# A change to a kernel

A Trainium2 kernel in raw Bass. Each change is traced through the code before it is run; then its result is given, and at the end why.

## The inputs

From the reference program:

~~~python
D_MODEL = 2048
BATCH = 1
SEQ = 512
DEPTH = 1
DEC_BATCH = 8
DEC_SEQ = 4
PAST_LEN = 2048
PAGE_SIZE = 128
D_MIX = D_MODEL
N_GROUPS = 4
D_GROUP = D_MIX // N_GROUPS
HEAD_DIM = 64
N_HEADS_FOX = D_GROUP // HEAD_DIM
N_HEADS_SB = D_GROUP // HEAD_DIM
POOL_WINDOWS = (2, 4, 8, 16)
POOL_MAX = max(POOL_WINDOWS)
POOL_CH = D_GROUP // len(POOL_WINDOWS)
CONV_W = 4
LRU_BLOCKS = 8
LRU_BLOCK_DIM = D_GROUP // LRU_BLOCKS
LRU_C = 8.0
D_FF = 4 * D_MODEL
D_IN = 9 * D_GROUP + N_HEADS_FOX
QBLOCK = 128
FORGET_BIAS = 2.0
EPS = 1e-6
kernel_name = 'hybrid_pool_rglru_fox_stickbreak_step'
~~~

The reference program's inputs, by name, type and shape:

~~~text
x_prompt: float32 [1, 512, 2048]
x_sample: float32 [8, 4, 2048]
cache_fox_kv: float32 [1, 160, 128, 2, 8, 64]
cache_fox_logf: float32 [1, 160, 128, 8]
cache_sb_kv: float32 [1, 160, 128, 2, 8, 64]
state_pool: float32 [1, 8, 15, 512]
state_conv: float32 [1, 8, 3, 512]
state_lru: float32 [1, 8, 512]
page_table: int32 [8, 16]
norm1_g: float32 [1, 2048]
w_in: float32 [1, 2048, 4616]
pool_w: float32 [1, 4, 128, 128]
pool_scale: float32 [1, 512]
conv_w: float32 [1, 4, 512]
conv_b: float32 [1, 512]
lru_wa: float32 [1, 8, 64, 64]
lru_ba: float32 [1, 512]
lru_wx: float32 [1, 8, 64, 64]
lru_bx: float32 [1, 512]
lru_lambda: float32 [1, 512]
fox_bf: float32 [1, 8]
fox_q_g: float32 [1, 64]
fox_k_g: float32 [1, 64]
out_g: float32 [1, 2048]
w_out: float32 [1, 2048, 2048]
norm2_g: float32 [1, 2048]
w_up: float32 [1, 2048, 8192]
w_down: float32 [1, 8192, 2048]
~~~

## The kernel

This version passes the check below. Parts that the changes do not touch are left out, as marked.

~~~python
from contextlib import ExitStack
import numpy as np
import concourse.bass as bass
from concourse import mybir
F32 = mybir.dt.float32
F32R = mybir.dt.float32r
I32 = mybir.dt.int32
ALU = mybir.AluOpType
ACT = mybir.ActivationFunctionType
AX_X = mybir.AxisListType.X
P = 128
D_MODEL, D_GROUP, D_FF = 2048, 512, 8192
SEQ, DEC_BATCH, DEC_SEQ = 512, 8, 4
NEW = DEC_BATCH * DEC_SEQ
TOK = SEQ + NEW
HALF = TOK // 2
# ... lines 17 to 19 left out
PAGE, PAST = 128, 2048
PAGES = PAST // PAGE
POOL_PAGES = 160
HEADS, HEAD_DIM = 8, 64
PAIRS = HEADS // 2
KEYS = PAST + NEW
KT = D_MODEL // P
GT = D_GROUP // P
ROWS = 32
POOL_MAX, CONV_W = 16, 4
# ... lines 30 to 37 left out
UP_UNITS, DOWN_UNITS, ROW_PAIRS = 32, 48, 8
UNITS_MLP = UP_UNITS + DOWN_UNITS
HID_SLOTS, RING, RAW = 7, 4, 6
# ... lines 41 to 48 left out
def window(s):
    return OPENS[s], OPENS[s + ROW_PAIRS]
HID_LOADS = window(DOWN_UNITS - 1)[1]
FIRST_TILES = window(0)[1]
def user_of(i):
# ... lines 54 to 65 stand in the diff
        return D_MODEL // 256
    k0, k1 = window(v - UP_UNITS)
    return k1 - k0
U_POOL, X_LRU, G_LRU, FQ, FK, FV, SQ, SK, SV = range(9)
Y_POOL, Y_LRU, Y_SB, Y_FOX = U_POOL, X_LRU, SQ, FQ
# ... lines 71 to 78 left out
for _name, _n in _W:
    PARAM[_name] = _at
    _at += _n
# ... lines 82 to 85 left out
for _name, _n in _K:
    CONST[_name] = _at
    _at += _n
# ... lines 89 to 92 left out
for _name, _n in _D:
    DCONST[_name] = _at
    _at += _n
N_DCONST = _at
def build_step(nc, xT, w_forget, weights, w_early, params, consts, dconsts, pool_w, lru_w, state_pool,
# ... lines 98 to 101 left out
    BASE = 16512
    A_CONST = BASE
    A_RAW = A_CONST + 8192 + 4096 + 2176
    A_PROJ = A_RAW + 6 * CHUNK * 4
# ... lines 106 to 108 left out
    def at(name, shape, dt, offset):
        return nc.alloc_sbuf_tensor_at(name, shape, dt, offset=offset)
    class Region:
        def __init__(self, start, end):
            self.next, self.end = start, end
        def take(self, name, shape, dt=F32):
# ... lines 115 to 117 left out
            assert self.next <= self.end, (name, self.next, self.end)
# ... lines 119 to 129 left out
    r.end += 4096
# ... lines 131 to 215 left out
    HALF_K = KT // 2
    A_N2 = A_PROJ + 8 * SLOT
    A_RES = A_PROJ + 4 * SLOT
    A_LINES = A_N2 + 8192
    A_XOP0 = A_LINES + 3 * HALF * 4
    XOP = 2 * HALF_K * HALF * 4
    A_UP_RAW = A_XOP0 + 2 * XOP
    A_UP_SUM = A_UP_RAW + RAW * 4096
    A_RING = BASE + XOP
    A_XOP6 = A_RING + 3 * 8192
    A_XOP = [A_XOP0, A_XOP0 + XOP, A_PROJ, A_PROJ + XOP, BASE, A_RES, A_XOP6]
# ... lines 227 to 232 stand in the diff
    A_SLOT = [A_RING, A_RING + 8192, A_RING + 2 * 8192, A_N2]
    ring = [at(f"ring{i}", [P, 2, 1024], F32R, A_SLOT[i]) for i in range(RING)]
    lines = at("lines", [P, 3, HALF], F32, A_LINES)
    hid_out = at("hid_out", [P, 7, 2, HALF], F32R, A_HID)
    hid_h, hid_f = hid_out[:, :, 0], hid_out[:, :, 1].bitcast(F32)
    ends_b = at("ends_b", [P, 2, HALF], F32, A_HID + 14 * HALF * 4)
    ends_a = at("ends_a", [P, 2, HALF], F32, A_XOP6 + XOP)
    HID = 14 * HALF * 4
    hid_in = [at(f"hid_in{o}", [P, n, HID_SLOTS, 2, HALF], F32R, a)
              for o, n, a in ((P1, 2, A_XOP0), (P6, 2, A_PROJ), (P7, 1, BASE), (P4, 1, A_RES), (P3, 1, A_XOP6))]
    IN_AT = {P1: (0, 0), P2: (0, 1), P6: (1, 0), P5: (1, 1), P7: (2, 0), P4: (3, 0), P3: (4, 0)}
    DOWN_AT = [A_UP_RAW + 3072 * i for i in range(RAW)] + [A_RING + 3072 * i for i in (6, 7)]
    down_raw = [at(f"down_raw{i}", [P, 768], F32, DOWN_AT[x]) for i, x in enumerate((5, 0, 3, 4, 6, 7, 1, 2))]
    down_sum = [at(f"down_sum{i}", [P, 768], F32, A_UP_RAW + 3072 * (RAW + i)) for i in range(2)]
    down_ring = [at(f"down_ring{i}", [P, 2, 768], F32R, (A_RING + 6144 * i) if i < RING - 1 else A_N2) for i in range(RING)]
# ... lines 248 to 252 left out
    bank = ctx.enter_context(nc.psum_tensor("bank", [P, 8, 512], F32))
# ... lines 254 to 356 left out
    f_max = sem("f_max")
    f_exp = sem("f_exp")
    f_prob, s_prob = sem("f_prob"), sem("s_prob")
    s_ln = sem("s_ln")
    s_diff = sem("s_diff")
    f_pt, s_pt = sem("f_pt"), sem("s_pt")
    f_ptsb, s_ptsb = sem("f_ptsb"), sem("s_ptsb")
    f_av, s_av = sem("f_av"), sem("s_av")
# ... lines 365 to 400 left out
    class After:
        def __init__(self, s, left):
            self.s, self.left = s, left
        def at(self, n):
            return self.s, self.left + n
    xr_in = [After(s, n) for s, n in zip(wo_loaded + v_first, (16 * KT // 2, 16 * KT // 2, 64, 64))]
    part_in = [After(s, n) for s, n in ((small_in, 5 * 16), (table_in, 16), (signs_in, 16), (early_outs, 4 * 16))]
    raw_in = [After(s, n) for s, n in zip(x_loaded + k_loaded[:2] + w_piece_in[:2], 4 * [16] + 2 * [1024] + 2 * [16])]
# ... lines 409 to 417 stand in the diff
    hid_high, hid_ready = After(d_total, 8), After(d_max, 8)
    a_joined, b_joined = After(d_own, 16), After(d_prob, 16)
    n_outs = [0]
    class Own:
# ... lines 422 to 427 left out
        def wait(self, n=None):
# ... lines 429 to 438 left out
    def high_part(act, c0, i=0, step=0):
# ... lines 440 to 444 left out
        nc.scalar.activation(w_hi[c0 % 2][:], w_raw[c0 % 2][:], ACT.Copy).then_inc(w_high, 1)
# ... lines 446 to 453 left out
    def low_part(dve, c0, i=0, step=0):
        dve.wait_ge(w_high, c0 + 1 + step * i)
        nc.vector.tensor_tensor(w_lo[c0 % 2][:], w_raw[c0 % 2][:], w_hi[c0 % 2][:].bitcast(F32),
                                ALU.subtract).then_inc(w_low, 1)
    def products(base, hi, lo, row, begin, end):
        spans = [(0, 0, SPAN), (1, SPAN, SPAN), (2, 2 * SPAN, 2 * THIRD)]
        def high():
            for b, t, n in spans:
                ins = nc.tensor.matmul(bank[:, base + b, 0:n], hi, row[:, t:t + n], start=begin, stop=end)
            return ins
        def low():
            for b, t, _ in spans[:2]:
                ins = nc.tensor.matmul(bank[:, base + b, 0:HALF], lo, row[:, t:t + HALF], start=False, stop=False)
            return ins
        if begin:
# ... lines 469 to 474 left out
    def y_products(base, hi, lo, row, begin, end):
        for w, part_, first in ((hi, 0, begin), (hi, 1, False), (lo, 0, False)):
            for h in range(2):
                t = TOK * part_ + HALF * h
                ins = nc.tensor.matmul(bank[:, base + h, 0:HALF], w, row[:, t:t + HALF], start=first,
                                       stop=(end and w is lo))
# ... lines 481 to 533 left out
    def copy_extra(act, out, n, done, rows=P):
# ... lines 535 to 537 left out
        nc.scalar.activation(out[:, :, EXTRA:], halves(bank[0:rows, b + 2, 0:2 * THIRD]), ACT.Copy).then_inc(extra, 1)
    def sum_tile(dve, out, n, per=0, i=0, rows=P):
        b = tile_of(n)
        dve.wait_ge(extra, n + 1 + per * i)
        nc.vector.tensor_tensor(out, out, bank[0:rows, b:b + 2, 0:HALF], ALU.add).then_inc(evac, 1)
    def gained_low(row, src, gain, s):
# ... lines 544 to 546 left out
        nc.vector.scalar_tensor_tensor(out=low_b(row), in0=x[:, :, EXTRA:], scalar=gain, in1=hi[:, :, EXTRA:],
                                       op0=ALU.mult, op1=ALU.subtract).then_inc(s, 1)
    def square_tile(act, src, t, tmp, k0, t0):
        if t >= t0 + 2:
            act.wait_ge(summed, k0 + t - 1)
        elif t0 > 0:
            act.wait_ge(y_low, k0 + t - 1)
        nc.scalar.activation(tmp[t % 2][:], src, ACT.Square).then_inc(squares, 1)
# ... lines 555 to 564 left out
    def group_norm_act(act, own):
        act.wait_ge(d_comb, 2 * DEC_BATCH)
        root(act, own, group_root(0)[:], J_Y, GT)
        for t in range(2 * GT):
# ... lines 569 to 572 left out
            nc.scalar.activation(y_row(t)[:, 0:TOK], n2_tmp[t % 2][:], ACT.Copy).then_inc(y_high, 1)
    def sum_square(dve, t, tmp, total, k0, t0):
        dve.wait_ge(squares, k0 + t + 1)
        if t == t0:
            nc.vector.tensor_copy(total[:], tmp[t % 2][:]).then_inc(summed, 1)
        else:
            dve.wait_ge(summed, k0 + t)
            nc.vector.tensor_tensor(total[:], total[:], tmp[t % 2][:], ALU.add).then_inc(summed, 1)
    def group_norm_dve(dve, early_copy):
        def low(t):
            dve.wait_ge(y_high, t + 1)
            row = y_row(t)
            nc.vector.tensor_tensor(row[:, TOK:], n2_tmp[t % 2][:], row[:, 0:TOK].bitcast(F32), ALU.subtract).then_inc(y_low, 1)
# ... lines 586 to 597 left out
    def sum_channels(pe, src, j):
        if j > J_Y + 1:
            pe.wait_ge(rstd, j)
        for h in range(2):
            ins = nc.tensor.matmul(sums_at(j)[:, h], ones, src[:, h * HALF:h * HALF + HALF], start=True, stop=True)
# ... lines 603 to 619 left out
    for _c in range(C_OUT):
        _g, _s = lru_step(_c)
        for _use, _on in ((("x", _g), _s == 1), (("pool", POOL_AT.get(_c)), _c in POOL_AT),
# ... lines 623 to 629 left out
    def piece_slot(v, block_):
        m = 4 * v + block_
        if v < UP_UNITS:
            return m % RAW, 16 * (m // RAW + 1)
        i = m % 8
        before = len(range(i, 4 * UP_UNITS, RAW)) if i < RAW else 0
        return i, 16 * (before + (v - UP_UNITS) // 2 + 1)
    def raw(v, block_):
        i, _ = piece_slot(v, block_)
        return (up_raw if v < UP_UNITS else down_raw)[i][:, 0:P * depth(v)]
    def sums(v, i):
# ... lines 641 to 653 stand in the diff
    def _(sp):
        pages = []
        def load_keys(u):
            b, x = divmod(u, 2)
            if x == 0:
# ... lines 659 to 680 left out
        for c in range(2, C_OUT):
# ... lines 682 to 702 left out
            if c == 24:
                sp.wait_ge(new_lf, 1)
                sp.wait_ge(lf_rows, 1)
                for b in range(DEC_BATCH):
                    r0 = ROWS * (b % 4) + ROWS - HEADS
                    k0 = 4 * PAGE + DEC_SEQ * b
                    sp.dma_start(decay[r0:r0 + HEADS, b // 4, k0:k0 + DEC_SEQ],
# ... lines 710 to 731 left out
        def store_part(i):
            if i in STORED:
                n = STORED.index(i)
# ... lines 735 to 759 left out
        for s in range(X_SLOTS):
            sp.wait_ge(xh_stored[s], 16 * ((STORED.index(LATE[0]) - 1 - s) // X_SLOTS + 1))
# ... lines 762 to 790 left out
        before = {0: (LAST_UP + 1, LAST_UP + 2), 1: (LAST_UP + 4,), 2: (LAST_UP,), 3: (LAST_UP + 1,),
                  6: (LAST_UP + 4, LAST_UP + 5), 7: (LAST_UP + 5, LAST_UP)}
        for v in range(UNITS_MLP):
            for b in (A11, A12, A21, A22) if v < UP_UNITS else (A21, A22, A11, A12) if v < UP_UNITS + 2 else (A11, A21, A12, A22):
                m = 4 * v + b
                i, _ = piece_slot(v, b)
# ... lines 797 to 801 left out
                elif v >= UP_UNITS:
                    sp.wait_ge(*product_done.at(AT[UP_UNITS - 1, P4] + 1))
                elif m >= RAW:
                    sp.wait_ge(*freed(m - RAW))
                if v < UP_UNITS:
                    src = w_up[v, b]
                else:
                    k0, k1 = window(v - UP_UNITS)
                    src = w_down[(v - UP_UNITS) % ROW_PAIRS, b][:, P * k0:P * k1]
                sp.dma_start(raw(v, b), src).then_inc(raw_in[i].s, 16)
# ... lines 812 to 818 left out
    def _(pool):
# ... lines 820 to 836 left out
        for g in range(GT):
# ... lines 838 to 867 left out
            nc.gpsimd.tensor_tensor(d[:], d[:], u, ALU.subtract).then_inc(pool_diff, 1)
# ... lines 869 to 918 left out
        def load_first(o):
            r, a = IN_AT[o]
            pool.wait_ge(*product_done.at(AT[LAST, o] + 1))
# ... lines 922 to 924 left out
        def load_part(i, r):
            last = REGIONS[r][-1]
            if i < HID_SLOTS:
                pool.wait_ge(*product_done.at(AT[LAST, last] + 1))
            else:
                pool.wait_ge(*product_done.at(AT[UP_UNITS + user_of(i - HID_SLOTS), last] + 1))
# ... lines 931 to 938 left out
        def add_rows(j):
            pool.wait_ge(res_stored[0], 16 * 7)
            pool.wait_ge(res_stored[1], 16)
            pool.wait_ge(*combined.at(2 * (UP_UNITS + j) + 2))
# ... lines 943 to 969 left out
    def _(act):
        own = Own(act, act_own)
        def f(out, in_, func, **kw):
            return nc.scalar.activation(out, in_, func, **kw)
        act.wait_ge(par_in, 16)
        act.sem_inc(w_high, 1)
        for q in range(4):
            act.wait_ge(piece_loaded(q), 16)
            f(w_hi[1][:, piece(q)], w_raw[1][:, piece(q)], ACT.Copy).then_inc(piece_high(q)[0], 1)
            act.wait_ge(x_loaded[q], 16)
            for t in range(4 * q, 4 * q + 4):
                f(high_of(x_act[:, t]), halves(x_in[:, t]), ACT.Copy, scale=pcol("norm1", t)).then_inc(a_high, 1)
        def gate_copy():
            act.wait_ge(gate_mm, 1)
            f(halves(gate_rows), spare, ACT.Copy).then_inc(gate_parts, 1)
# ... lines 985 to 1027 left out
        def pool_out(g):
            act.wait_ge(src_out, 32)
            act.wait_ge(spare_mm, SPARE["pool", g] + 1)
            f(halves(proj[:, Y_POOL, g]), spare, ACT.Copy, scale=pcol("pool_scale", g)).then_inc(spare_read, 1)
# ... lines 1032 to 1099 left out
        def v_store(n):
            act.wait_ge(v_turned, n + 1)
            x, tt = divmod(n, 5)
            if tt < 4:
                f(v_tok[x][:, tt], bank[:, turn_bank(n)], ACT.Copy).then_inc(v_stored, 1)
            else:
                act.wait_ge(c_ready, x + 1)
                f(v_new[x][0:NEW], bank[0:NEW, turn_bank(n)], ACT.Copy).then_inc(v_stored, 1)
# ... lines 1108 to 1111 left out
        f(c_prompt[0:HEADS], pc[0:HEADS], ACT.Copy).then_inc(v_stored, 1)
# ... lines 1113 to 1123 left out
        def prompt_exp(i):
            n = (i % 4 + 1) * P
            act.wait_ge(f_max, i + 1)
            if i >= 2:
                act.wait_ge(f_pt, i - 1)
            f(pf[i % 2][:, 0:n], bank[:, 0, 0:n], ACT.Exp, bias=stat[:, i % 2, 0:1],
              accum_out=stat[:, i % 2, 1:2]).then_inc(f_exp, 1)
        def prompt_turned(k):
            n = (k % 4 + 1) * P
            act.wait_ge(s_pt, k + 1)
            if k >= 1:
                act.wait_ge(s_av, k)
            f(pts[:, 0:n], bank[:, 2, 0:n], ACT.Copy).then_inc(s_ptsb, 1)
        def prompt_weights(i):
# ... lines 1138 to 1141 left out
            f(ps[i % 2][:, 0:n], pa[i % 2][:, 0:n], ACT.Exp).then_inc(s_prob, 1)
        def prompt_out(k):
            h, q = divmod(k, 4)
            o = HEAD_DIM * ((h + 1) % 2)
            act.wait_ge(s_av, k + 1)
# ... lines 1147 to 1166 left out
        def seq_turned(u):
# ... lines 1168 to 1172 left out
            own.then(f(pt_t[:], bank[:, 5].rearrange("p (j r) -> p j r", j=4), ACT.Copy))
            f(pt_new[0:NEW], bank[0:NEW, 6, 2 * P:3 * P], ACT.Copy).then_inc(d_ptsb, 1)
# ... lines 1175 to 1215 left out
        for i in range(UNITS - 1):
# ... lines 1217 to 1235 left out
            for n in {UNITS - 4: (0, 1), UNITS - 3: (2, 3), UNITS - 2: (4,)}.get(i, ()):
                early_square(n)
        last_units()
        end_stage(act, 1)
        group_norm_act(act, own)
        def op_high_part(n):
# ... lines 1242 to 1249 stand in the diff
            f(part_of(n, 0), factor(v, o), ACT.Copy).then_inc(op_high.s, 1)
        for t in range(KT):
            c = C_OUT + t // 2
            if t % 2 == 0 and c + 1 < C_MLP:
                high_part(act, c + 1)
            if t == KT - 2:
                act.wait_ge(w_low, C_MLP)
                act.wait_ge(strips, 4 * (C_MLP - 1))
                for n in range(RING - 1):
                    op_high_part(n)
            act.wait_ge(added, t + 1)
            square_tile(act, x_res[:, t], t, n2_tmp, K_2, 0)
        root(act, own, n2_tmp[3][:], J_2, KT)
# ... lines 1263 to 1296 stand in the diff
        def hidden_high(v):
            act.wait_ge(*hid_mixed.at(v + 1))
            f(hid_h, hid_f, ACT.Copy).then_inc(hid_high.s, 1)
        for n, (v, o) in enumerate(RUN):
            if o == P1:
                copy_line(v, n, ROOT_LINE)
            if o == P6:
                copy_line(v, n, MID_LINE)
            if o == P7:
                copy_line(v, n, TOP_LINE)
            if n + RING < len(RUN):
# ... lines 1308 to 1313 stand in the diff
                first_squares(v)
                second_squares(v)
            if o == P6 and 1 <= v <= UP_UNITS:
                hidden_high(v - 1)
    @block.vector
    def _(dve):
# ... lines 1320 to 1328 left out
        for q in range(4):
            dve.wait_ge(*piece_high(q))
            v.tensor_tensor(w_lo[1][:, piece(q)], w_raw[1][:, piece(q)], w_hi[1][:, piece(q)].bitcast(F32), ALU.subtract
# ... lines 1332 to 1335 left out
        def input_sums(first, end):
            for q in range(first, end):
# ... lines 1338 to 1340 left out
                v.tensor_tensor(x_sq[:, 0:4], x_sq[:, 0:4], x_sq[:, 4 * q:4 * q + 4], ALU.add).then_inc(x_folds, 1)
            for n in (2, 1) if end == 4 else ():
                dve.wait_ge(x_folds, 5 - n)
                v.tensor_tensor(x_sq[:, 0:n], x_sq[:, 0:n], x_sq[:, n:2 * n], ALU.add).then_inc(x_folds, 1)
# ... lines 1345 to 1349 left out
        def channel_vectors():
# ... lines 1351 to 1355 left out
            own.then(v.tensor_tensor(derived[:, 8:12], derived[:, 8:12], derived[:, 16:20], ALU.add))
# ... lines 1357 to 1360 left out
        def forget_sum():
            low = sq_tmp[0:HEADS]
            dve.wait_ge(scaled, 1)
            own.then(v.tensor_scalar(low, logit[:], par[0:HEADS, PARAM["fox_b"]:PARAM["fox_b"] + 1], 0.0,
                                     ALU.add, ALU.min))
            own.wait()
            dve.wait_ge(lf_ln, 1)
            v.tensor_tensor(logit[:], low, rs_tmp[0:HEADS], ALU.subtract).then_inc(new_lf, 1)
        def decay_sums():
            dve.wait_ge(lf_rows, 1)
            dve.wait_ge(decay_in, 16 * 8)
            for g in range(2):
                v.tensor_tensor_scan(decay[:, g], ones[:, 0:1].to_broadcast([P, 4 * PAGE + NEW]), decay[:, g], 0.0,
                                     ALU.mult, ALU.add).then_inc(decay_sum, 1)
        def decay_rows():
# ... lines 1376 to 1378 left out
            for g in range(2):
                v.tensor_scalar(decay[:, g], decay[:, g], dstat[:, 16 + g:17 + g], -1.0, ALU.add, ALU.mult
# ... lines 1381 to 1383 left out
        def convolve(g):
# ... lines 1385 to 1398 left out
            own.then(v.tensor_scalar(y, x[:, 0:SEQ], tap(PRE), pcol("conv_b", g), ALU.mult, ALU.add))
            own.then(v.tensor_scalar(ys, ext_conv[:, g, :, PRE:], tap(PRE), pcol("conv_b", g), ALU.mult, ALU.add))
            for back in range(1, CONV_W):
                own.wait()
                a = v.scalar_tensor_tensor(out=y[:, back:], in0=x[:, 0:SEQ - back], scalar=tap(PRE - back),
                                           in1=y[:, back:], op0=ALU.mult, op1=ALU.add)
# ... lines 1405 to 1412 left out
        def gate_bounds(g):
            for n, (name, e) in enumerate((("a", lr), ("x", li))):
                dve.wait_ge(spare_read, SPARE[name, g] + 1)
                v.tensor_scalar(e[:], e[:], 1e38, 1.0, ALU.min, ALU.add).then_inc(gates_in, 1)
# ... lines 1417 to 1537 left out
        def pad_queries(x):
            for h in range(2):
                o = HEAD_DIM * h
                for a in range(PAIRS):
                    src = proj[o:o + HEAD_DIM, (FQ, SQ)[x], a, SEQ:].rearrange("p (b t) -> p b t", b=DEC_BATCH)
                    r0 = 8 * a + DEC_SEQ * h
                    v.tensor_copy(q_pad[x][o:o + HEAD_DIM, :, a, r0:r0 + DEC_SEQ], src).then_inc(q_padded, 1)
# ... lines 1545 to 1547 left out
        v.tensor_tensor_scan(pc[0:HEADS], ones[0:HEADS, 0:1].to_broadcast([HEADS, SEQ]), logit[:, 0:SEQ], 0.0,
                             ALU.mult, ALU.subtract).then_inc(c_ready, 1)
# ... lines 1550 to 1552 left out
        v.tensor_tensor(c_prompt[HEAD_DIM:], pc[0:HEADS], c_prompt[0:HEADS].bitcast(F32), ALU.subtract).then_inc(c_ready, 1)
        dve.wait_ge(kv_stored, 16 * 3)
        def prompt_max(i):
            n = (i % 4 + 1) * P
            dve.wait_ge(f_score, i + 1)
            v.tensor_reduce(stat[:, i % 2, 0:1], bank[:, 0, 0:n], AX_X, ALU.max, negate=True).then_inc(f_max, 1)
        def prompt_turned(k):
            n = (k % 4 + 1) * P
            dve.wait_ge(f_pt, k + 1)
            if k >= 1:
                dve.wait_ge(f_av, k)
            v.tensor_copy(ptf[:, 0:n], bank[:, 2, 0:n]).then_inc(f_ptsb, 1)
        def prompt_out(k):
            h, q = divmod(k, 4)
            o = HEAD_DIM * (h % 2)
            dve.wait_ge(f_av, k + 1)
            v.tensor_copy(proj[o:o + HEAD_DIM, Y_FOX, h // 2, P * q:P * q + P], bank[o:o + HEAD_DIM, 3, 0:P]
                          ).then_inc(f_y, 1)
        def prompt_sums(i):
# ... lines 1572 to 1579 left out
            v.tensor_tensor(a, z, pc[:, 0:n], ALU.subtract).then_inc(s_diff, 1)
        def prompt_prob(i):
            n = (i % 4 + 1) * P
            dve.wait_ge(f_exp, i + 1)
            own.then(v.reciprocal(stat[:, i % 2, 2:3], stat[:, i % 2, 1:2]))
            own.wait()
            v.tensor_scalar(pf[i % 2][:, 0:n], pf[i % 2][:, 0:n], stat[:, i % 2, 2:3], None, ALU.mult
                            ).then_inc(f_prob, 1)
# ... lines 1588 to 1598 left out
        def seq_sums(u):
# ... lines 1600 to 1609 left out
            v.tensor_tensor(d_p[:, SEQ:], bank[:, 5, 0:NEW], d_r[:, SEQ:], ALU.subtract).then_inc(d_diff, 1)
# ... lines 1611 to 1641 left out
        def early_copy(i):
            t = EARLY_TILES[i // 2]
            if i in STORED:
                n = STORED.index(i)
# ... lines 1646 to 1652 left out
        def part_add(n):
# ... lines 1654 to 1658 left out
            v.tensor_tensor(s, s, y_tmp[:, 0:TOK - DEC_SEQ], ALU.add).then_inc(y_part_sum, 1)
        def new_add(g):
            dve.wait_ge(y_part_sq, 7 + g)
            v.tensor_reduce(y_total[:, g, TOK - DEC_SEQ:], y_new[:, g], AX_X, ALU.add).then_inc(y_part_sum, 1)
        def last_add(g):
            dve.wait_ge(y_part_sq, 9 + g)
            dve.wait_ge(y_part_sum, 6)
            v.tensor_tensor(y_total[:, g], y_total[:, g], n2_tmp[g][:], ALU.add).then_inc(y_part_sum, 1)
# ... lines 1667 to 1715 left out
        def add_to_x(t):
            dve.wait_ge(strips, 4 * (C_OUT + t // 2) + 2 * (t % 2) + 2)
            b = tile_of(T_OUT + t)
            v.tensor_tensor(halves(x_res[:, t]), halves(x_res[:, t]), bank[:, b:b + 2, 0:HALF], ALU.add).then_inc(added, 1)
        def norm_parts(t):
            sum_square(dve, t, n2_tmp, n2_tmp[2], K_2, 0)
        def join(t):
# ... lines 1723 to 1725 left out
            v.tensor_tensor(x_res[:, t], x_res[:, t], x_part[:, t], ALU.add).then_inc(x_joined, 1)
        def op_low_part(n):
            u, o = RUN[n]
            dve.wait_ge(*op_high.at(n + 1))
            v.tensor_tensor(part_of(n, 1), factor(u, o), part_of(n, 0).bitcast(F32), ALU.subtract).then_inc(op_low.s, 1)
        def raw_here(u, b):
# ... lines 1732 to 1744 stand in the diff
            v.tensor_tensor(sums(u, 1), sums(u, 0), raw(u, A11), ALU.subtract).then_inc(s2_made.s, 1)
        def sum_3(u):
            dve.wait_ge(*s1_made.at(u + 1))
            raw_here(u, A11)
            v.tensor_tensor(raw(u, A21), raw(u, A11), raw(u, A21), ALU.subtract).then_inc(s3_made.s, 1)
        def sum_4(u):
            dve.wait_ge(*op_low.at(AT[u, P6] + 1))
            raw_here(u, A12)
            dve.wait_ge(*s2_made.at(u + 1))
            v.tensor_tensor(sums(u, 1), raw(u, A12), sums(u, 1), ALU.subtract).then_inc(s4_made.s, 1)
        for t in range(KT):
            if t == 0:
                for i in LATE:
                    slot = STORED.index(i)
# ... lines 1759 to 1768 stand in the diff
            join(t)
            dve.wait_ge(x_joined, t + 1)
            add_to_x(t)
            if t >= 1:
                norm_parts(t - 1)
        norm_parts(KT - 1)
        dve.wait_ge(rstd, J_2 + 1)
        def normed_row(t):
            dve.wait_ge(*((res_stored[0], 16 * 7) if t < KT - 2 else (res_stored[1], 16)))
            v.scalar_tensor_tensor(out=x_res[:, t], in0=x_res[:, t], scalar=pcol("norm2", t), in1=n2_tmp[3][:],
# ... lines 1779 to 1805 stand in the diff
            s = u - UP_UNITS
            if 1 <= u < UP_UNITS:
                dve.wait_ge(*a_squared.at(u))
            elif s == ROW_PAIRS:
                dve.wait_ge(*a_squared.at(UP_UNITS))
# ... lines 1811 to 1814 left out
            out = rows[s][:, 0:4:3] if 0 <= s < ROW_PAIRS else ends_a[:]
            v.tensor_tensor(out, lines[:, ROOT_LINE:TOP_LINE + 1:2], banks(u, 0), ALU.add
                            ).then_inc(combined.s, 1)
        def second_ends(u):
            dve.wait_ge(*product_done.at(AT[u, P3] + 1))
# ... lines 1820 to 1828 left out
            out = rows[s][:, 1:3] if 0 <= s < ROW_PAIRS else ends_b[:]
            v.tensor_tensor(out, lines[:, MID_LINE:TOP_LINE + 1], banks(u, 1), ALU.add).then_inc(combined.s, 1)
        def mix_hidden(u):
            dve.wait_ge(*a_squared.at(u + 1))
            dve.wait_ge(*b_squared.at(2 * u + 2))
            v.tensor_tensor(hid_f[:, P5], ends_b[:, 0], hid_f[:, P1], ALU.subtract).then_inc(hid_first.s, 1)
            v.tensor_tensor(hid_f[:, P7], hid_f[:, P3], ends_b[:, 0], ALU.subtract).then_inc(hid_first.s, 1)
            dve.wait_ge(*hid_first.at(2 * u + 1))
            v.tensor_tensor(hid_f[:, P6], hid_f[:, P3], hid_f[:, P5], ALU.subtract).then_inc(hid_second.s, 1)
            dve.wait_ge(*hid_second.at(u + 1))
            v.tensor_tensor(hid_f[:, P4], hid_f[:, P2], hid_f[:, P6], ALU.subtract).then_inc(hid_mixed.s, 1)
        def hidden_low(u):
            dve.wait_ge(*hid_high.at(u + 1))
            v.tensor_tensor(hid_f, hid_f, hid_h.bitcast(F32), ALU.subtract).then_inc(hid_ready.s, 1)
        def join_a(u):
# ... lines 1844 to 1849 left out
            dve.wait_ge(*combined.at(2 * u + 1))
            v.tensor_tensor(rows[j][:, 0:4:3], rows[j][:, 0:4:3], ends_a[:], ALU.add).then_inc(a_joined.s, 1)
        def join_b(u):
# ... lines 1853 to 1858 left out
            dve.wait_ge(*combined.at(2 * u + 2))
            v.tensor_tensor(rows[j][:, 1:3], rows[j][:, 1:3], ends_b[:], ALU.add).then_inc(b_joined.s, 1)
        for n, (u, o) in enumerate(RUN):
            if o == P7:
                first_ends(u)
# ... lines 1864 to 1872 stand in the diff
                mix_hidden(u - 1)
            if o == P2 and u > UP_UNITS + ROW_PAIRS:
                join_b(u - 1)
            if o == P5 and 1 <= u <= UP_UNITS:
                hidden_low(u - 1)
            if o == P4 and u >= UP_UNITS + ROW_PAIRS:
                join_a(u)
            if u + 1 < UNITS_MLP and o in (P6, P5, P7):
                {P6: sum_1, P5: sum_2, P7: sum_3}[o](u + 1)
        join_b(UNITS_MLP - 1)
    @block.tensor
    def _(pe):
        mm = nc.tensor.matmul
        pe.sem_inc(strips, 4)
        def gate_products(q):
            pe.wait_ge(x_loaded[q], 16)
            for t in range(4):
                for h in range(2):
                    ins = mm(spare[ROWS * t:ROWS * t + ROWS, h], w_gate[:, 4 * q + t],
# ... lines 1892 to 1902 left out
        def gate_logits():
            pe.wait_ge(consts_in, 16)
            pe.wait_ge(gate_parts, 1)
            for h in range(2):
                ins = mm(spare[0:HEADS, h], cc("sum_rows", 0, HEADS), gate_rows[:, h * HALF:h * HALF + HALF], start=True,
# ... lines 1908 to 1913 left out
        def small_product(use, w, x):
# ... lines 1915 to 1922 left out
            for h in range(2):
                ins = mm(spare[:, h], w, x[:, h * HALF:h * HALF + HALF], start=True, stop=True)
# ... lines 1925 to 1943 left out
        for c in range(2, C_OUT):
# ... lines 1945 to 1956 left out
            def group_sums():
                p = EARLY_AT.index(c - 1)
                pe.wait_ge(y_sq, p + 1)
                pe.wait_ge(head_rs, c - HEAD_AT)
                for h in range(2):
                    ins = mm(spare[:, h], ones, y_sum[:, h * HALF:h * HALF + HALF], start=True, stop=True)
# ... lines 1963 to 1995 left out
        def scores(i):
# ... lines 1997 to 2000 left out
            if i >= 1:
                pe.wait_ge(f_exp, i)
# ... lines 2003 to 2013 left out
        def turn(k, x):
            pe.wait_ge((f_prob, s_prob)[x], k + 1)
# ... lines 2016 to 2019 left out
            src, n = (pf, ps)[x][k % 2], k % 4 + 1
# ... lines 2021 to 2023 left out
        def weigh(k):
# ... lines 2025 to 2031 left out
            for j in range(q + 1):
                for x in range(2):
# ... lines 2034 to 2037 left out
                    if j == q:
                        ins.then_inc((f_av, s_av)[x], 1)
# ... lines 2040 to 2072 left out
        def seq_shift(u):
            if u % 2 == 0:
                pe.wait_ge(d_top, u // 2 + 1)
                mm(bank[:, 4, 200:201], top[:], minus_one, start=True, stop=True).then_inc(d_shift, 1)
            else:
                pe.wait_ge(d_diff, u // 2 + 1)
                mm(bank[:, 4, 200:201], dc("after", 0, P), d_r[:, 0:1], start=True, stop=True).then_inc(d_shift, 1)
# ... lines 2080 to 2083 left out
        def seq_sum(u):
            pe.wait_ge(d_part, u // 2 + 1)
            mm(bank[:, 4, 202:203], dc("same_row", 0, P), dstat[:, 7:8], start=True, stop=True).then_inc(d_total, 1)
        def seq_weigh(u, pieces=range(4)):
            x = u % 2
            pe.wait_ge(d_ptsb, u + 1)
            for c in pieces:
# ... lines 2091 to 2096 left out
                for j in range(4):
                    ins = mm(bank[ROWS * j:ROWS * j + ROWS, 6], pt_t[:, c, ROWS * j:ROWS * j + ROWS], v_ring[:, (4 * u + c) % V_SLOTS, j],
                             start=(c == 0), stop=(c == 3))
                ins.then_inc(d_av, 1)
        def seq_combine(u):
            pe.wait_ge(d_own, u + 1)
            pe.wait_ge(d_scale, u + 1)
            for a in range(PAIRS):
                ins = mm(bank[:, 6, DEC_SEQ * a:DEC_SEQ * a + DEC_SEQ], o_own[:, P * a:P * a + P], dstat[:, 12:16],
                         start=True, stop=True)
            ins.then_inc(d_comb, 1)
        def early_product(i, part_):
# ... lines 2109 to 2116 left out
            for k in (2 * part_, 2 * part_ + 1):
                y = proj[:, EARLY[k // GT], k % GT, HALF * h:HALF * h + HALF]
                ins = mm(bank[:, early_bank(i), 0:HALF], wo[t % 2][:, k], y, start=(k == 0), stop=(k == 2 * GT - 1))
# ... lines 2120 to 2181 left out
        def mean_square():
            pe.wait_ge(summed, K_2 + KT)
            sum_channels(pe, n2_tmp[2], J_2)
        mean_square()
        BANK = {P1: X_BANK, P2: 0, P6: X_BANK, P5: 1, P7: X_BANK, P4: 2, P3: 1}
# ... lines 2187 to 2195 stand in the diff
            if o == P7:
# ... lines 2197 to 2204 stand in the diff
            def operand(k):
                if u < UP_UNITS:
                    return x_op[o][:, :, k]
                r, a = IN_AT[o]
                return hid_in[r][:, a, (k0 + k) % HID_SLOTS]
            for k in range(depth(u)):
                i = k0 + k
                if u == UP_UNITS and k == 0:
                    pe.wait_ge(first_in[o], 16)
                if u > UP_UNITS and o == P1 and i >= FIRST_TILES:
# ... lines 2215 to 2222 stand in the diff
            for k in range(depth(u)):
# ... lines 2224 to 2230 stand in the diff
    c = np.zeros((P, N_CONST), np.float32)
    def put(name, a):
        c[:, CONST[name]:CONST[name] + a.shape[1]] = a
    i, j = np.indices((P, P))
    put("ident", (i == j).astype(np.float32))
# ... lines 2236 to 2239 left out
    _, g, t = np.indices((P, GT, POOL_MAX))
# ... lines 2241 to 2355 left out
~~~

## The check

Each version is built for the chip and then run in the instruction-level simulator with its race detector on. The run must end, and the outputs must be finite and agree with the reference within bounds. A version can fail by a data race, a semaphore race, a deadlock, NaN or inf, wrong values, a read of memory that it has not written, or a refusal by the build. The simulator fills memory that was never written with NaN and refuses most reads of bytes that still belong to an earlier tile.

## Change 1, to the kernel above

~~~diff
--- before.py
+++ after.py
@@ -54,12 +54,16 @@
     return max(s for s in range(DOWN_UNITS) if window(s)[0] <= i)
 A11, A12, A21, A22 = range(4)
 P1, P2, P6, P5, P7, P4, P3 = range(7)
-RUN = []
-for _v in range(UNITS_MLP):
-    RUN += [(_v, P1), (_v - 1, P3)] if _v not in (0, UP_UNITS) else [(_v - 1, P3)] * (_v > 0) + [(_v, P1)]
+PLAIN = Q11, Q12, Q21, Q22 = range(7, 11)
+X01 = 11
+RUN = [(0, _o) for _o in PLAIN]
+for _v in range(1, UNITS_MLP):
+    RUN += [(_v, P1), (_v - 1, P3)] if _v not in (1, UP_UNITS) else [(_v - 1, P3)] * (_v > 1) + [(_v, P1)]
     RUN += [(_v, _o) for _o in (P2, P6, P5, P7, P4)]
 RUN.append((UNITS_MLP - 1, P3))
-X_HIGH_AT, X_LOW_AT = {0: P7, 1: P4, 2: P3}, {1: P7, 2: P4, 3: P3}
+X_ORDER = {_o: _n + 1 for _n, _o in enumerate((P1, P2, X01, P3, P5, P7, P6, P4))}
+X_LOW_ORDER = {_o: _n + 1 for _n, _o in enumerate((P1, P2, X01, P3, P5, P6, P4, P7))}
+X_MIX_AT, X_HIGH_AT, X_LOW_AT = 2, {2: P6, 3: P4}, {3: P6, 4: P4, 5: P7}
 AT = {_x: _n for _n, _x in enumerate(RUN)}
 def depth(v):
     if v < UP_UNITS:
@@ -227,6 +231,7 @@
     A_HID = A_RES + XOP
     assert A_UP_SUM + 2 * 4096 <= A_END
     x_op = [at(f"x_op{o}", [P, 2, HALF_K, HALF], F32R, A_XOP[o]) for o in range(7)]
+    x_01 = at("x_01", [P, 2, HALF_K, HALF], F32R, A_XOP[P6])
     x_dif = {o: at(f"x_dif{o}", [P, HALF_K, HALF], F32, A_XOP[o] + XOP // 2) for o in (P6, P5, P7, P4)}
     up_raw = [at(f"up_raw{i}", [P, 1024], F32, A_UP_RAW + 4096 * i) for i in range(RAW)]
     up_sum = [at(f"up_sum{i}", [P, 1024], F32, A_UP_SUM + 4096 * i) for i in range(2)]
@@ -409,9 +414,9 @@
     hid_loaded = [After(s, n) for s, n in zip(v_loaded + k_loaded[2:] + [lf_gather], (1024, 1024, 960, 960, 1024, 1024, 144))]
     x_normed, x_mixed, product_done = After(d_shift, 16), After(d_weight, 16), After(d_pt, 16)
     x_op_high, x_op_low = After(f_score, 32), After(s_score, 32)
-    s1_made, s2_made, s3_made, s4_made = (After(s, 32) for s in (f_max, f_exp, f_prob, s_prob))
+    s1_made, s2_made, s3_made, s4_made = (After(s, 31) for s in (f_max, f_exp, f_prob, s_prob))
     op_high, op_low = After(f_pt, 32), After(s_pt, 32)
-    line_copied, combined = After(f_av, 32), After(s_av, 32)
+    line_copied, combined = After(f_av, 29), After(s_av, 30)
     a_relu, a_squared = After(s_ln, 32), After(s_diff, 32)
     b_relu, b_squared = After(d_ln, 8), After(d_diff, 8)
     hid_first, hid_second, hid_mixed = (After(s, 8) for s in (d_stat, d_top, d_part))
@@ -641,13 +646,15 @@
         return (up_sum if v < UP_UNITS else down_sum)[i][:, 0:P * depth(v)]
     def factor(v, o):
         return {P1: raw(v, A11), P2: raw(v, A12), P6: sums(v, 1), P5: sums(v, 0), P7: raw(v, A21), P4: raw(v, A22),
-                P3: sums(v, 1)}[o]
+                P3: sums(v, 1)}[o] if o not in PLAIN else raw(v, PLAIN.index(o))
     def part_of(n, i):
         u = RUN[n][0]
         return (ring if u < UP_UNITS else down_ring)[n % RING][:, i, 0:P * depth(u)]
     def freed(m):
         v, b = divmod(m, 4)
-        return {A11: s3_made.at(v + 1) if v else op_low.at(1), A12: s4_made.at(v + 1), A21: op_low.at(AT.get((v, P7), 0) + 1),
+        if v == 0:
+            return op_low.at(AT[0, PLAIN[b]] + 1)
+        return {A11: s3_made.at(v + 1), A12: s4_made.at(v + 1), A21: op_low.at(AT.get((v, P7), 0) + 1),
                 A22: op_low.at(AT.get((v, P4), 0) + 1)}[b]
     block = ctx.enter_context(nc.Block())
     @block.sync
@@ -1242,8 +1249,8 @@
             v, o = RUN[n]
             if n >= RING:
                 act.wait_ge(*product_done.at(n - RING + 1))
-            if o in (P1, P2, P4):
-                i, count = piece_slot(v, {P1: A11, P2: A12, P4: A22}[o])
+            if o in (P1, P2, P4) or o in PLAIN:
+                i, count = piece_slot(v, {P1: A11, P2: A12, P4: A22, Q11: A11, Q12: A12, Q21: A21, Q22: A22}[o])
                 act.wait_ge(*raw_in[i].at(count))
             else:
                 act.wait_ge(*{P6: s2_made, P5: s1_made, P7: s3_made, P3: s4_made}[o].at(v + 1))
@@ -1263,34 +1270,38 @@
         def op_source(o):
             if o in x_dif:
                 return x_dif[o][:]
-            k0, h = {P1: (0, 0), P2: (HALF_K, 0), P3: (HALF_K, 1)}[o]
+            k0, h = {P1: (0, 0), P2: (HALF_K, 0), X01: (0, 1), P3: (HALF_K, 1)}[o]
             return x_res[:, k0:k0 + HALF_K, HALF * h:HALF * h + HALF]
-        X_READY = {P1: x_normed.at(8), P2: x_normed.at(KT), P6: x_mixed.at(2), P5: x_mixed.at(1), P7: x_mixed.at(3),
+        X_READY = {P1: x_normed.at(8), P2: x_normed.at(KT), X01: x_normed.at(KT), P6: x_mixed.at(3), P5: x_mixed.at(1), P7: x_mixed.at(2),
                    P4: x_mixed.at(4), P3: x_normed.at(KT)}
         def x_high(o):
             act.wait_ge(*X_READY[o])
-            f(x_op[o][:, 0], op_source(o), ACT.Copy).then_inc(x_op_high.s, 1)
+            f((x_01 if o == X01 else x_op[o])[:, 0], op_source(o), ACT.Copy).then_inc(x_op_high.s, 1)
         x_high(P1)
         x_high(P2)
         op_high_part(RING - 1)
-        x_high(P6)
-        x_high(P5)
+        for o in (X01, P3, P5, P7):
+            x_high(o)
         def copy_line(v, n, line):
             act.wait_ge(*product_done.at(n + 1))
-            if v:
+            if v >= 2:
                 act.wait_ge(*combined.at(2 * v - (1 if line == ROOT_LINE else 0)))
             f(lines[:, line], bank[:, 4 * (v % 2) + X_BANK, 0:HALF], ACT.Copy).then_inc(line_copied.s, 1)
         def first_relu(v):
-            act.wait_ge(*combined.at(2 * v + 1))
-            f(ends_a[:], ends_a[:], ACT.Relu).then_inc(a_relu.s, 1)
+            if v == 0:
+                act.wait_ge(*product_done.at(AT[0, Q22] + 1))
+            else:
+                act.wait_ge(*combined.at(2 * v + 1))
+            f(ends_a[:], bank[:, 0:2, 0:HALF] if v == 0 else ends_a[:], ACT.Relu).then_inc(a_relu.s, 1)
         def first_squares(v):
             act.wait_ge(*a_relu.at(v + 1))
             if v:
                 act.wait_ge(hid_stored, 16 * v)
             f(hid_f[:, 0:7:6], ends_a[:], ACT.Square).then_inc(a_squared.s, 1)
         def second_squares(v):
-            act.wait_ge(*combined.at(2 * v + 2))
-            f(ends_b[:], ends_b[:], ACT.Relu).then_inc(b_relu.s, 1)
+            if v:
+                act.wait_ge(*combined.at(2 * v + 2))
+            f(ends_b[:], bank[:, 2:4, 0:HALF] if v == 0 else ends_b[:], ACT.Relu).then_inc(b_relu.s, 1)
             act.wait_ge(*b_relu.at(v + 1))
             f(hid_f[:, P2], ends_b[:, 1], ACT.Square).then_inc(b_squared.s, 1)
             f(ends_b[:, 0], ends_b[:, 0], ACT.Square).then_inc(b_squared.s, 1)
@@ -1308,6 +1319,10 @@
                 op_high_part(n + RING)
             if n in X_HIGH_AT:
                 x_high(X_HIGH_AT[n])
+            if o == Q22:
+                first_relu(v)
+                first_squares(v)
+                second_squares(v)
             if o == P4 and v < UP_UNITS:
                 first_relu(v)
             if o == P3 and v < UP_UNITS:
@@ -1732,13 +1747,13 @@
             i, count = piece_slot(u, b)
             dve.wait_ge(*raw_in[i].at(count))
         def sum_1(u):
-            if u:
+            if u >= 2:
                 dve.wait_ge(*op_low.at(AT[u - 1, P5] + 1))
             raw_here(u, A21)
             raw_here(u, A22)
             v.tensor_tensor(sums(u, 0), raw(u, A21), raw(u, A22), ALU.add).then_inc(s1_made.s, 1)
         def sum_2(u):
-            if u:
+            if u >= 2:
                 dve.wait_ge(*op_low.at(AT[u - 1, P3] + 1))
             raw_here(u, A11)
             dve.wait_ge(*s1_made.at(u + 1))
@@ -1759,10 +1774,6 @@
                     dve.wait_ge(xh_stored[slot % X_SLOTS], 16 * (slot // X_SLOTS + 1))
             if t % 2 == 0 and t < KT - 2:
                 low_part(dve, C_OUT + t // 2 + 1)
-            if t == KT - 3:
-                sum_1(0)
-                sum_2(0)
-                sum_3(0)
             if t == KT - 2:
                 for m in range(RING - 1):
                     op_low_part(m)
@@ -1779,27 +1790,27 @@
                                    op0=ALU.mult, op1=ALU.mult).then_inc(x_normed.s, 1)
         def quarter(i, h):
             return x_res[:, HALF_K * i:HALF_K * i + HALF_K, HALF * h:HALF * h + HALF]
-        def mixed(o, a, b):
-            v.tensor_tensor(x_dif[o][:], a, b, ALU.subtract).then_inc(x_mixed.s, 1)
+        def mixed(o, a, b, op=ALU.subtract):
+            v.tensor_tensor(x_dif[o][:], a, b, op).then_inc(x_mixed.s, 1)
         def x_low(o, src):
-            dve.wait_ge(*x_op_high.at(o + 1))
-            v.tensor_tensor(x_op[o][:, 1], src, x_op[o][:, 0].bitcast(F32), ALU.subtract).then_inc(x_op_low.s, 1)
+            dve.wait_ge(*x_op_high.at(X_ORDER[o]))
+            op = x_01 if o == X01 else x_op[o]
+            v.tensor_tensor(op[:, 1], src, op[:, 0].bitcast(F32), ALU.subtract).then_inc(x_op_low.s, 1)
         for t in range(HALF_K + 3):
             normed_row(t)
         x_low(P1, quarter(0, 0))
         for t in range(HALF_K + 3, KT):
             normed_row(t)
         dve.wait_ge(*x_normed.at(KT))
-        mixed(P5, quarter(0, 1), quarter(0, 0))
         x_low(P2, quarter(1, 0))
         op_low_part(RING - 1)
-        dve.wait_ge(*x_mixed.at(1))
-        mixed(P6, quarter(1, 1), x_dif[P5][:])
+        x_low(X01, quarter(0, 1))
+        x_low(P3, quarter(1, 1))
+        mixed(P5, quarter(0, 1), quarter(0, 0))
         mixed(P7, quarter(1, 1), quarter(0, 1))
-        dve.wait_ge(*x_mixed.at(3))
-        dve.wait_ge(*x_op_low.at(1))
-        mixed(P4, quarter(1, 0), x_dif[P6][:])
-        x_low(P6, x_dif[P6][:])
+        sum_1(1)
+        sum_2(1)
+        sum_3(1)
         x_low(P5, x_dif[P5][:])
         def first_ends(u):
             dve.wait_ge(*line_copied.at(3 * u + 3))
@@ -1864,9 +1875,16 @@
             if o == P3:
                 second_ends(u)
             if n in X_LOW_AT:
-                x_low(X_LOW_AT[n], x_dif[X_LOW_AT[n]][:] if X_LOW_AT[n] in x_dif else quarter(1, 1))
+                x_low(X_LOW_AT[n], x_dif[X_LOW_AT[n]][:])
             if n + RING < len(RUN):
                 op_low_part(n + RING)
+            if n == X_MIX_AT:
+                dve.wait_ge(*product_done.at(AT[0, Q21] + 1))
+                dve.wait_ge(*x_mixed.at(2))
+                mixed(P6, x_dif[P7][:], quarter(0, 0), ALU.add)
+                dve.wait_ge(*x_mixed.at(3))
+                dve.wait_ge(*x_op_low.at(X_LOW_ORDER[X01]))
+                mixed(P4, quarter(1, 0), x_dif[P6][:])
             if o == P1:
                 sum_4(u)
             if o == P2 and 1 <= u <= UP_UNITS:
@@ -2187,9 +2205,11 @@
         def product(n):
             u, o = RUN[n]
             pe.wait_ge(*op_high.at(n + 1))
-            if o == P1 and u >= 2:
+            if u == 2 and o in (P1, P2):
+                pe.wait_ge(*(b_relu if o == P1 else a_relu).at(1))
+            if o == P1 and u >= 3:
                 pe.wait_ge(*line_copied.at(3 * (u - 1)))
-            if o in (P2, P5, P4) and u >= 2:
+            if o in (P2, P5, P4) and u >= 3:
                 pe.wait_ge(*combined.at(2 * (u - 1)))
             if o == P6:
                 pe.wait_ge(*line_copied.at(3 * u + 1))
@@ -2197,8 +2217,8 @@
                 pe.wait_ge(*line_copied.at(3 * u + 2))
             if o == P3:
                 pe.wait_ge(*combined.at(2 * u + 1))
-            if u == 0:
-                pe.wait_ge(*x_op_high.at(o + 1))
+            if u == 1:
+                pe.wait_ge(*x_op_high.at(X_ORDER[o]))
             k0 = window(u - UP_UNITS)[0] if u >= UP_UNITS else 0
             out = bank[:, 4 * (u % 2) + BANK[o], 0:HALF]
             first, last = o in (P1, P2, P5, P4), depth(u) - 1
@@ -2215,8 +2235,8 @@
                     pe.wait_ge(*hid_loaded[i % HID_SLOTS].at(80 * ((i + HID_SLOTS - FIRST_TILES) // HID_SLOTS)))
                 cols = slice(P * k, P * k + P)
                 mm(out, part_of(n, 0)[:, cols], operand(k)[:, 0], start=(first and k == 0), stop=False, skip_group_check=True)
-            if u == 0:
-                pe.wait_ge(*x_op_low.at(o + 1))
+            if u == 1:
+                pe.wait_ge(*x_op_low.at(X_LOW_ORDER[o]))
             for k in range(depth(u)):
                 mm(out, part_of(n, 0)[:, P * k:P * k + P], operand(k)[:, 1], start=False, stop=False, skip_group_check=True)
             pe.wait_ge(*op_low.at(n + 1))
@@ -2224,7 +2244,30 @@
                 ins = mm(out, part_of(n, 1)[:, P * k:P * k + P], operand(k)[:, 0], start=False, stop=(k == last),
                          skip_group_check=True)
             ins.then_inc(product_done.s, 1)
-        for n in range(len(RUN)):
+        def plain_product(n, h):
+            _, o = RUN[n]
+            b = PLAIN.index(o)
+            x = ((P1, P2), (X01, P3))[h][b % 2]
+            operand = x_01 if x == X01 else x_op[x]
+            out = bank[:, ((0, 3), (2, 1))[h][b // 2], 0:HALF]
+            pe.wait_ge(*op_high.at(n + 1))
+            pe.wait_ge(*x_op_high.at(X_ORDER[x]))
+            for k in range(HALF_K):
+                mm(out, part_of(n, 0)[:, P * k:P * k + P], operand[:, 0, k], start=(b % 2 == 0 and k == 0), stop=False,
+                   skip_group_check=True)
+            pe.wait_ge(*op_low.at(n + 1))
+            for k in range(HALF_K):
+                mm(out, part_of(n, 1)[:, P * k:P * k + P], operand[:, 0, k], start=False, stop=False, skip_group_check=True)
+            pe.wait_ge(*x_op_low.at(X_LOW_ORDER[x]))
+            for k in range(HALF_K):
+                ins = mm(out, part_of(n, 0)[:, P * k:P * k + P], operand[:, 1, k], start=False,
+                         stop=(b % 2 == 1 and k == HALF_K - 1), skip_group_check=True)
+            if h == 1:
+                ins.then_inc(product_done.s, 1)
+        for h in range(2):
+            for n in range(len(PLAIN)):
+                plain_product(n, h)
+        for n in range(len(PLAIN), len(RUN)):
             product(n)
     ctx.close()
 def constants():
~~~

### Trace

1. The diff, hunk by hunk.
- RUN: unit 0 becomes four plain products Q11..Q22 (n 0..3). Unit 1 starts at n=4. New order tables.
- `x_01` aliases A_XOP[P6].
- Bases: `s1..s4_made` 31, `line_copied` 29, `combined` 30.
- `factor` and `freed` learn about unit 0.
- ACT: `op_high_part` takes plain pieces, new `x_high` order, relu and squares of unit 0 come from banks 0:4.
- DVE: sums of unit 0 removed, `sum_1/2/3(1)` placed in the prologue, `mixed` reordered, P6 and P4 made at n=2.
- PE: `plain_product`, and bank waits for u=2.

2. RUN numbers: 0..3 plain, 4 (1,P1), 5 (1,P2), 6 (1,P6), 7 (1,P5), 8 (1,P7), 9 (1,P4), 10 (2,P1), 11 (1,P3). `product_done` gets one increment per plain n in h=1, then one per product, so at(n+1) stays right.

3. Do the new bases match? Unit 0 makes no sums, so unit 1's first `s1_made` is 33 = 31+2. Its first line copy is 33 = 29+4 and its first combine is 33 = 30+3. `a_relu`, `a_squared`, `b_relu` and `b_squared` keep unit 0's increments. These close.

4. Is the plain arithmetic right? h=0 sends b//2 = 0,1 to banks 0 and 3. h=1 sends them to banks 2 and 1. `ends_a` takes banks 0:2, the two diagonal blocks. `ends_b` takes 2:4, whose entry 0 is block row 0, token half 1, as `mix_hidden` expects in `ends_b[:, 0] - P1`. P6 = (q11-q01)+q00 equals q11-(q01-q00). Correct.

5. Do the x orders match? ACT issues P1, P2, X01, P3, P5, P7, then P6 at n=2 and P4 at n=3: counts 1..8 of X_ORDER. DVE issues P1, P2, X01, P3, P5, then P6, P4, P7 at n=3,4,5, which is X_LOW_ORDER. `x_mixed` is P5, P7, P6, P4 = 1..4, equal to X_READY.

6. Is x_01 overwritten while in use? Its last reader is Q21 in h=1. `mixed(P6)` writes the aliased low half after `product_done.at(3)`, and `x_high(P6)` waits `x_mixed.at(3)`, which follows it. Closed.

7. Can hid_out overwrite part of x_res, if x_res lies at A_RES (its allocation is left out)? The squares of unit 0 follow `x_high(P4)` on ACT, which waits `x_mixed.at(4)`. `mixed(P4)` is the last reader of quarter(1,0). The reads of quarter(1,1) precede `x_op_low` 4, which Q12 needs before its `product_done`, and `first_relu` waits `product_done` 4. Closed. `mixed(P4)` itself waits `x_mixed` 3 and the X01 low part, so the readers of quarter(0,*) are finished.

8. PSUM: unit 1 uses banks 4..7. Unit 2 P1 (X_BANK) waits `b_relu` and P2 (bank 0) waits `a_relu`. Banks 1 and 2 follow behind those waits on PE. Unit 3 waits `line_copied.at(6)` and `combined.at(4)` = 34, which are unit 1's. Closed.

9. Deadlock at the start? `op_high_part(6)` waits `product_done` 3 and `s2_made.at(2)`=33, made in the DVE prologue. `sum_1(1)` needs pieces m=6,7, which SP issues after `op_low` 1 and 2, done at t=KT-2. DVE n=2 waits `product_done` 3, which needs op parts 0..3 and x parts 1..4, all issued earlier. No cycle.

10. The raw slots, RAW=6: m=0..3 take slots 0..3. Unit 1's A11 is m=4 in slot 4 and A12 is m=5 in slot 5. A21 m=6 goes to slot 0 and A22 m=7 to slot 1. Unit 2: m=8 slot 2, m=9 slot 3, m=10 slot 4, m=11 slot 5. SP issues `sp.wait_ge(*freed(m - RAW))`. For m=6..9, `freed` is `op_low.at(1..4)`, right for unit 0 because its pieces are read only by op high and low.

11. m=10: `freed(4)` has v=1, b=A11, giving `s3_made.at(v + 1)` = 31+2 = 33. Which readers of raw(1,A11) exist? `sum_2(1)`, `sum_3(1)`, and `factor(1,P1)` = `raw(v, A11)` in op_high_part(4) and op_low_part(4). Does `s3_made` 33 cover the last two? For a middle unit such as u=5, `sum_3(5)` is issued at (4,P7), while (5,P1) is two places later in RUN and its op_low_part was issued two places before, so s3 implies them. For unit 1 `sum_3(1)` now stands in the DVE prologue, directly before `x_low(P5...)`, while op_low_part(4) is issued in the loop at n=0. The cover is absent for unit 1.

12. Does anything else order them? op_high_part(4) on ACT at n=0 waits `product_done.at(1)`, i.e. all four h=0 products and Q11 of h=1. That needs x_op_low 3 only, and does not feed `sum_3(1)`. SP's earlier waits for m=8,9 are `op_low` 3 and 4, also prologue counts. So the DMA of (2,A21) into slot 4 may start as soon as `sum_3(1)` finishes, with ACT's and DVE's reads of raw(1,A11) unordered against it. The old code had exactly this case for unit 0, closed by `s3_made.at(v+1) if v else op_low.at(1)`. The unit whose sums sit in the prologue is now 1, and the exception stayed with 0.

13. Could the omitted SP lines cover m=10? The printed chain reaches `elif m >= RAW` for the up units, and `before` has keys 0..3, 6 and 7 with tuples based on LAST_UP, which belong to the down slots. The printed wait for m=10 remains freed(4).

14. Timing: before `product_done` 1 PE must run about five products of 24 matmuls with 272 columns. After its inputs are ready DVE needs only three 2176-element mixes and three 1024-element sums. The DMA therefore tends to land before or during the ACT read. op_high_part's `raw_in[4].at(16)` is a ge wait and does not stop this; a second load only raises the count.

15. Slot 5: `freed(5)` = `s4_made.at(2)`, issued at n=4 after op_low_part(5) at n=1. It closes, as do A21 and A22 of unit 1 through `op_low` of n=8 and n=9.

16. Weighing: counts, banks, arithmetic and x aliases hold. The one fault is the reload of slot 4 against the readers of raw(1,A11), unordered on every schedule. Wrong values would follow from it, but the race detector should report it first. Forecast: a data race on up_raw slot 4.

Verdict before the run: it fails with a data race (chance of passing: 6 in 100).

### Result

The version failed with a data race.

~~~text
RaceCondition: Single-core race (core 0)
WRITE(up_raw4_162) without proper synchronization with prior op READ(up_raw4_162) which is DVE instruction #898, but this WRITE is only synchronized with DVE instructions through #896. The current op is SDMA packets on HWDGE queue of SP (qSPDynamicHW) engines 0,1,2,3,4,5,6,7,8,9,10,11,12,13,14,15 (#273 on engine 0).
Prior Instruction I-11473 : DVE TensorTensor wait:S[f_pt]>=37 out=[dt.float32r@ring0_166_set+1024:[[2048, 128], [1, 1024]]] in=[dt.float32@up_raw4_162_set:[[1024, 128], [1, 1024]], dt.float32@ring0_166_set:[[2048, 128], [1, 1024]]] op=AluOpType.subtract  update:S[s_pt]++1
Current Instruction I-2035 :  SP DMACopy wait:S[f_prob]>=33 out=[dt.float32@up_raw4_162_set:[[1024, 128], [1, 1024]]] in=[dt.float32@w_up_set+1310720:[[1024, 128], [1, 1024]]] queue=qSPDynamicHW mode=Copy oob_is_err=True cce_op=AluOpType.bypass single_packet=False ant_dge_precooked=True  update:S[k_loaded0]+=16
~~~

## Trying a fix

Steps 11 and 12 found it. In the message, `f_prob` 33 is `freed(4)`, `s3_made.at(2)`; the unordered reader, waiting `f_pt` 37, is `op_low_part(4)` on `up_raw4`. Its own `s_pt` increment, to 37, is what the reload must await.

~~~diff
--- before.py
+++ after.py
@@ -655,5 +655,5 @@
         if v == 0:
             return op_low.at(AT[0, PLAIN[b]] + 1)
-        return {A11: s3_made.at(v + 1), A12: s4_made.at(v + 1), A21: op_low.at(AT.get((v, P7), 0) + 1),
+        return {A11: s3_made.at(v + 1) if v > 1 else op_low.at(AT[v, P1] + 1), A12: s4_made.at(v + 1), A21: op_low.at(AT.get((v, P7), 0) + 1),
                 A22: op_low.at(AT.get((v, P4), 0) + 1)}[b]
     block = ctx.enter_context(nc.Block())
~~~

`AT[1, P1]` is 4, so SP waits `s_pt` 37. That follows `op_high_part(4)` through `f_pt` 37, and `sum_2(1)` and `sum_3(1)`, earlier on DVE. No cycle appears: part 4 needs `product_done` 1, whose inputs do not need piece 10. From unit 2 on the low part precedes `sum_3`. No count changes. The remaining risk is another race, hidden behind this one, in the reordered x operands or left-out waits. Chance of passing: 77 in 100.

The patched version failed with a data race.

~~~text
RaceCondition: Single-core race (core 0)
WRITE(down_ring1_190) without proper synchronization with prior op WRITE(ring0_166) which is DVE instruction #1454, but this WRITE is only synchronized with DVE instructions through #1453.
Prior Instruction I-12889 : DVE TensorTensor wait:S[f_pt]>=253 out=[dt.float32r@ring0_166_set+1024:[[2048, 128], [1, 1024]]] in=[dt.float32@up_sum1_165_set:[[1024, 128], [1, 1024]], dt.float32@ring0_166_set:[[2048, 128], [1, 1024]]] op=AluOpType.subtract  update:S[s_pt]++1
Current Instruction I-8198 : ACT Activation wait:S[x_loaded0]>=384 out=[dt.float32r@down_ring1_190_set:[[1536, 128], [1, 256]]] in=[dt.float32@down_raw0_179_set:[[768, 128], [1, 256]], 0, 1, 0] func=ActivationFunctionType.Copy  update:S[f_pt]++1
~~~

### A second try, on top of the first

The first fault is gone; another that it hid now shows. `f_pt` 253 is `op_high.at(221)`: the prior write is `op_low_part(220)`, for (31, P3), into `ring0`. The ACT write is the high part of `n` 221, (32, P1), into `down_ring1`, whose bytes from 6144 overlap the last 2048 of `ring0`. It waits `product_done` 218 only. Change 1 removed three entries: formerly these were `n` 223 and 224, in slots 3 and 0, so the smaller down slots began aligned. A wait for 221 there would deadlock through unit 31's TOP_LINE copy. The repair must restore that alignment, with the first four slots kept since `ring3` opens late. From `n` 4 the slot becomes `n - 1` modulo 4, and part 4, reusing slot 3, needs `product_done` 4.

~~~diff
--- before.py
+++ after.py
@@ -650,5 +650,5 @@
     def part_of(n, i):
         u = RUN[n][0]
-        return (ring if u < UP_UNITS else down_ring)[n % RING][:, i, 0:P * depth(u)]
+        return (ring if u < UP_UNITS else down_ring)[(n - (n >= RING)) % RING][:, i, 0:P * depth(u)]
     def freed(m):
         v, b = divmod(m, 4)
@@ -1249,5 +1249,5 @@
             v, o = RUN[n]
             if n >= RING:
-                act.wait_ge(*product_done.at(n - RING + 1))
+                act.wait_ge(*product_done.at(max(RING, n - RING + 1)))
             if o in (P1, P2, P4) or o in PLAIN:
                 i, count = piece_slot(v, {P1: A11, P2: A12, P4: A22, Q11: A11, Q12: A12, Q21: A21, Q22: A22}[o])
~~~

Now 220 uses slot 3 and 221 slot 0, last used by 217, which `product_done` 218 covers. 222 and 223 overlap up slots of 217 to 219, covered by 219 and 220. Waiting for count 4 before part 4 makes no cycle: the plain products need only operands issued in the prologues. From 8 on, reuse is four apart. The remaining risk is a further hidden fault in the down units or in left-out lines. Chance of passing: 80 in 100.

The patched version passed the check.

The run confirms the last patch; the patched version was not run on a chip. The two patches together cure both faults: the reload follows the reads of `raw(1, A11)`, and down slots again begin over free bytes. The first patch was run without the second, but neither hunk of the last patch was tested alone, `max(RING, n - RING + 1)` included. Part 4 now waits for Q22 instead of Q11, giving up that overlap. "since `ring3` opens late" guesses, from `A_N2`, at left-out lines.

## Why change 1 failed

Two rules decide the case. First, a wait covers only what is ordered before the increments it counts. The message shows this: the load is synchronized with DVE only up to a point short of the read. Before the change unit 1's sums stood in the loop, behind the high and low parts of the same piece, so the count of the third sum covered them.

Second, a slot number alone shows which bytes are reused only among tiles of one layout. Where up tiles of 8192 bytes give way to down tiles of 6144, the wait on the product four places back is enough if the first down part starts at slot 0. It is not enough at slot 1, where `down_ring1` reaches into `ring0`, which the part one place back had just filled. The number of entries before it in RUN set that, and no printed line asserts it.

A chip would be exposed too (not run): the Trainium skill, page "Trainium Architecture — The Big Picture", calls unsynced concurrent access to one memory a real hazard. The load could replace weights still to be read, and the early ACT write could replace bytes of `ring0` that product 220 still has to read.

The trace in hindsight. The forecast was right about the first failure. Step 11 decided it, with step 12 excluding other orderings. The message names only the DVE reader; by the same printed lines the ACT read is unordered too.

Step 16 is false in "The one fault": the renumbering of step 2 also shifted the ring slots at the passage to the down units. No step checked that passage, and the second run found it.

Step 7 is false in "The reads of quarter(1,1) precede `x_op_low` 4": `mixed(P7, quarter(1, 1), quarter(0, 1))` reads it after `x_low(P3, ...)`. The later `x_mixed` waits close that read, so the step's conclusion stands. The step also assumes where x_res lies.

Step 14 is false in "three 2176-element mixes": the prologue has two, P5 and P7. Its statement of where the load tends to land is a guess.

Step 13 rested on left-out SP lines, and the printed wait settles it. The patched version's pass bears out the closures claimed for later accesses only as far as this check goes.

To carry over. When work that stands for a buffer's last use is moved earlier for one unit, check that the reload's wait still covers every other reader of that buffer, and move any first-unit exception to the unit that now has the early work. When entries are added to or removed from a list whose index picks a ring slot, recount the slot at each place where the ring's layout changes.
